# A change to a kernel

A Trainium2 kernel in raw Bass. Each change is traced through the code before it is run; then its result is given, and at the end why.

## The inputs

From the reference program:

~~~python
D_MODEL = 1024
BATCH = 1
SEQ = 512
DEPTH = 2
CHUNK = 64
EPS = 1e-6
HEAD_DIM = 64
H_A = D_MODEL // (2 * HEAD_DIM)
A_PREV_CHUNKS = 8
MAX_REL_DIST = 256
H_B = D_MODEL // (2 * HEAD_DIM)
H_B_KV = H_B // 4
B_WINDOW = 128
B_PREV_CHUNKS = B_WINDOW // CHUNK
ATTN_PROJ = 3 * H_A * HEAD_DIM + H_B * HEAD_DIM + 2 * H_B_KV * HEAD_DIM
D_INNER = 2 * D_MODEL
SSM_HEAD_DIM = 64
SSM_HEADS = D_INNER // SSM_HEAD_DIM
SSM_GROUPS = 4
SSM_STATE = 128
SSM_CONV = 4
SSD_CHUNK = 64
SSM_CONV_CH = D_INNER + 2 * SSM_GROUPS * SSM_STATE
SSM_PROJ = D_INNER + SSM_CONV_CH + SSM_HEADS
D_FF = ((8 * D_MODEL // 3 + 127) // 128) * 128
FFN_CONV = 3
N_A_LAYERS = DEPTH // 2
N_B_LAYERS = DEPTH - N_A_LAYERS
CONV_WIDTH = 31
DIFF_HEADS = 8
DIFF_HEAD_DIM = 64
DIFF_V_DIM = 2 * DIFF_HEAD_DIM
ROT_DIM = DIFF_HEAD_DIM // 4
ROPE_THETA = 500000.0
Q_BLOCK = 128
MEM_TOKENS = 256
MEM_HEADS = 4
MEM_HEAD_DIM = D_MODEL // MEM_HEADS
FFN_HIDDEN = -(-(8 * D_MODEL) // (3 * 256)) * 256
def setup_inputs(seed=0):
    out = dict(first_inputs(seed))
    for name, value in second_inputs(seed + 1).items():
        if name != "x":
            out[name + "_2"] = value
    return out
def setup_inputs(seed=0):
    import zlib
    import numpy as np
    out = dict(_drawn_inputs(seed))
    spreads = {}
    factors = {'q_norm_a': 7.153,
     'k_norm_a': 7.672,
     'q_norm_b': 5.0,
     'k_norm_b': 4.255,
     'ffn_conv_b': 3.245,
     'norm_mix_2': 5.823,
     'norm_mem_2': 8.0,
     'norm_ffn_2': 4.509,
     'norm_final_2': 25.63,
     'conv_b_pw1_2': 8.0,
     'conv_b_dw_2': 4.812,
     'conv_ln_g_2': 4.957,
     'conv_ln_b_2': 8.0,
     'conv_b_pw2_2': 5.491,
     'kv_norm_2': 6.828,
     'diff_lambda_q1_2': 3.634,
     'diff_lambda_k1_2': 7.067,
     'diff_lambda_k2_2': 7.846,
     'diff_subln_g_2': 170.124,
     'sinks': 64.0}
    for name, (base, spread) in spreads.items():
        noise = np.random.default_rng([zlib.crc32(name.encode()), seed]).standard_normal(out[name].shape)
        drawn = base * np.exp(spread * noise) if base else spread * noise
        out[name] = __import__('jax').numpy.asarray(drawn.astype(out[name].dtype))
    for name, factor in factors.items():
        out[name] = (out[name] * factor).astype(out[name].dtype)
    return out
~~~

## The kernel

This version passes the check below. Parts that the changes do not touch are left out, as marked.

~~~python
import math
from contextlib import ExitStack
import numpy as np
import concourse.bass as bass
from concourse import mybir
F32 = mybir.dt.float32
F32R = mybir.dt.float32r
BF16 = mybir.dt.bfloat16
I32 = mybir.dt.int32
ALU = mybir.AluOpType
ACT = mybir.ActivationFunctionType
AX_X = mybir.AxisListType.X
ds = bass.ds
P = 128
S = 512
D = 1024
KD = D // P
NT = S // P
# ... lines 19 to 25 left out
M = 256
CONVW = 31
RMS_EPS = 1e-6
LN_EPS = 1e-5
MASKED = -1e30
LAMBDA_INIT = 0.8 - 0.6 * math.exp(-0.3 * 1)
BANKS = 4
SLOTS = 4
SLAB = 8
PROB_LAG, TURN_LAG = 1, 3
PROBS = 4
# ... lines 37 to 70 left out
        self.per = len(self.slabs)
def plan(names):
    out, slab, chunk = {}, 0, 0
# ... lines 74 to 76 left out
        st = Stream(name, chunks, kc, slab, chunk)
# ... lines 78 to 81 left out
def each(eng, n, body, peel=0, tail=0, start=0):
    first = start + peel
# ... lines 84 to 100 left out
    def __init__(self, scores, nk, scale, sink=None, rel=None):
        self.scores, self.nk, self.scale, self.sink, self.rel = scores, nk, scale, sink, rel
# ... lines 103 to 110 left out
def build(nc, A, out, stages=ALL):
    ST = plan([n for s in stages for n in OF[s]])
    SLABS = sum(st.chunks * st.per for st in ST.values())
    nxt = {s: stages[i + 1] if i + 1 < len(stages) else None for i, s in enumerate(stages)}
    with ExitStack() as ctx:
        sems = {}
        def sem(name):
            if name not in sems:
                sems[name] = ctx.enter_context(nc.semaphore(name))
            return sems[name]
        base = (nc.sbuf_base + 63) // 64 * 64
        cursor = [base]
        high = [base]
        def sb(name, shape, dt=F32):
            t = nc.alloc_sbuf_tensor_at(name, [shape[0] if shape[0] > 1 else 1] + list(shape[1:]), dt, offset=cursor[0])
            n = int(np.prod(shape[1:])) * (2 if dt == BF16 else 4)
            cursor[0] += (n + 31) // 32 * 32
            high[0] = max(high[0], cursor[0])
            assert cursor[0] <= nc.sbuf_usable_end, (name, cursor[0] - nc.sbuf_usable_end)
            return t
# ... lines 131 to 135 left out
        ident = sb("ident", [P, P])
        ones = sb("ones", [P, P])
        ident_b = sb("ident_b", [P, P], BF16)
        masks_b = sb("masks_b", [P, 3, P], BF16)
        eps = sb("eps", [P, 2])
        rstd = sb("rstd", [P, S])
        acc = sb("acc", [P, S])
        sq = sb("sq", [P, 2, S])
# ... lines 144 to 147 left out
        arena = cursor[0]
# ... lines 149 to 154 left out
        cursor[0] = arena
        oh = sb("oh", [P, KD, S], F32R)
        ol = sb("ol", [P, KD, S], F32R)
        a_prob_t = sb("a_prob_t", [P, PROBS, S])
        a_pt_t = sb("a_pt_t", [P, 2, S])
# ... lines 160 to 170 left out
        cursor[0] = arena
# ... lines 172 to 174 left out
        cursor[0] = a_common
# ... lines 176 to 179 left out
        cursor[0] = x_start
        m_hi = sb("m_hi", [P, KD, M], F32R)
        m_lo = sb("m_lo", [P, KD, M], F32R)
        m_in = sb("m_in", [P, KD, M])
        cursor[0] = a_common
        d_q = sb("d_q", [P, KD, S])
        d_k = sb("d_k", [P, KD, S])
        d_v = sb("d_v", [P, NT, D])
        cosine = sb("cosine", [P, S])
        sine = sb("sine", [P, S])
        rot = sb("rot", [P, P])
        freq = sb("freq", [P, 1])
# ... lines 192 to 200 stand in the diff
        c_u = sb("c_u", [P, 2, CONVW - 1 + S])
# ... lines 202 to 208 stand in the diff
        s_xbc = sb("s_xbc", [P, 24, S])
        s_acs_h = sb("s_acs_h", [32, S], F32R)
        s_acs_l = sb("s_acs_l", [32, S], F32R)
        s_one = sb("s_one", [32, 32], F32R)
        s_tok = sb("s_tok", [P, 3, NT, SSMH])
        s_el = sb("s_el", [P, NT, SSMH])
# ... lines 215 to 217 left out
        cursor[0] = arena
        s_dt = sb("s_dt", [32, 8, S])
        s_acs = s_dt[:, 6, :]
        cursor[0] = arena
# ... lines 222 to 224 left out
        cursor[0] = x_start
# ... lines 226 to 228 left out
        bank = [ctx.enter_context(nc.psum_tensor(f"bank{i}", [P, 512], F32)) for i in range(8)]
        NORM_BANK = bank[7]
        def col(name, c=0):
            return cols[:, ds(COL[name] + c, 1)] if not isinstance(c, int) else cols[:, COL[name] + c:COL[name] + c + 1]
# ... lines 233 to 250 left out
        a_score, a_max, a_exp, a_prob, a_turn, a_pt, a_pv, a_oh, a_ol = (
            sem(n) for n in ("a_score", "a_max", "a_exp", "a_prob", "a_turn", "a_pt", "a_pv", "a_oh", "a_ol"))
        cst_in, cst_ready, rel_in, rel_ready, rel_out = (
            sem(n) for n in ("cst_in", "cst_ready", "rel_in", "rel_ready", "rel_out"))
# ... lines 255 to 282 left out
        UNITS = {"attn": attn_units()}
        def mem_units():
            units, groups = [], []
            for h in range(KD // 2):
                first = len(units)
# ... lines 288 to 296 left out
        def diff_units():
            units, groups = [], []
            for h in range(KD):
                first = len(units)
# ... lines 301 to 308 left out
                groups.append((first, len(units), [h]))
            return units, groups
        UNITS["diff"] = diff_units()
        def kv_round(l):
            return 1 if l == 0 or "mem_kv0" not in ST else 2
        def c_steps(p):
            return (CONVW - CPE + 1) * p
        m_landed, m_half, m_split = sem("m_landed"), sem("m_half"), sem("m_split")
        r_rot, r_t, r_c, r_done = sem("r_rot"), sem("r_t"), sem("r_c"), sem("r_done")
# ... lines 318 to 324 stand in the diff
        c_msum, c_mrow, c_cent, c_csq, c_cacc, c_norm, c_silu = (
            sem(n) for n in ("c_msum", "c_mrow", "c_cent", "c_csq", "c_cacc", "c_norm", "c_silu"))
        s_tap, s_conv, s_xbc_done, s_v, s_e, s_tp, s_tokd, s_eld = (
            sem(n) for n in ("s_tap", "s_conv", "s_xbc_done", "s_v", "s_e", "s_tp", "s_tokd", "s_eld"))
        s_turn, s_copied, s_cbp, s_cbd, s_xw_d, s_xd_d, s_u, s_state = (
            sem(n) for n in ("s_turn", "s_copied", "s_cbp", "s_cbd", "s_xw_d", "s_xd_d", "s_u", "s_state"))
        s_bc, s_exp, s_mask, s_dec, s_cp, s_m, s_y, s_yb, s_yz, s_sq, s_sum, s_root, s_yn = (
            sem(n) for n in ("s_bc", "s_exp", "s_mask", "s_dec", "s_cp", "s_m", "s_y", "s_yb", "s_yz", "s_sq", "s_sum",
                             "s_root", "s_yn"))
        s_yh, s_yl, s_e0, s_zd = sem("s_yh"), sem("s_yl"), sem("s_e0"), sem("s_zd")
        s_split, s_rec = sem("s_split"), sem("s_rec")
# ... lines 336 to 360 left out
        def _(pool):
# ... lines 362 to 373 left out
            def split_stream(st, first=None):
                def turn(i, chunks, between=None):
                    for j in range(chunks):
                        for t, nb in enumerate(st.slabs):
                            o = j * st.per + t
                            if between is not None and o == SLOTS:
                                between()
                            s = st.slab0 + o
                            slot = s % SLOTS
                            n = slice(0, nb * P)
                            pool.wait_ge(w_half, s + 1 + i * 4 * st.per)
                            pool.tensor_tensor(w_lo[:, slot, n], w_raw[:, slot, n], w_hi[:, slot, n].bitcast(F32),
                                               ALU.subtract).then_inc(w_split, 1)
                turns = st.chunks // 4
                if first is not None:
                    turn(0, 4, first)
                with pool.Fori(0 if first is None else 1, turns) as i:
# ... lines 391 to 396 stand in the diff
                pool.wait_ge(s_tokd, 2)
                for g in range(NGRP):
                    x = s_xt[:, g % 2, :, :].rearrange("p a (h d) -> p a h d", d=64)
                    xw = s_st[:, g % 2].rearrange("p a (h d) -> p a h d", d=64)
                    pool.wait_ge(s_copied, 5 * g + 4)
                    if g >= 2:
                        pool.wait_ge(s_y, 8 * (g - 1))
                    pool.tensor_tensor(xw, x[:, 0:NT - 1], by_head(s_tok[:, 2], g, NT - 1), ALU.mult).then_inc(s_xw_d, 1)
# ... lines 405 to 411 stand in the diff
            xs = [0]
            fs = [0]
            def gemm(st, hi, lo, n, ready, after=None, peel=0, tail=0, start=0, stop=None, after_i=None):
                def chunk(c, j, i):
                    b = bank[(st.chunk0 + j) % BANKS][:, 0:n]
                    pe.wait_ge(bank_free, st.chunk0 + c + 1)
                    k = 0
                    for t, nb in enumerate(st.slabs):
                        slot = (st.slab0 + j * st.per + t) % SLOTS
                        pe.wait_ge(w_split, SLOTS + st.slab0 + c * st.per + t + 1)
                        for q in range(nb):
                            if j == 0:
                                ready(k)
                            wh = w_hi[:, slot, q * P:(q + 1) * P]
                            wl = w_lo[:, slot, q * P:(q + 1) * P]
                            last = k == st.kc - 1
                            pe.matmul(b, wh, hi[:, k, 0:n], start=(k == 0), stop=False)
                            pe.matmul(b, wh, lo[:, k, 0:n], start=False, stop=False)
                            mm = pe.matmul(b, wl, hi[:, k, 0:n], start=False, stop=last)
                            k += 1
                        mm.then_inc(w_used, 1)
                    if after is not None:
                        after(c, j)
                    if after_i is not None:
                        after_i(c, j, i)
                each(pe, stop or st.chunks, chunk, peel, tail, start)
            def v_turn(src, v, new, n, bnk):
                pe.wait_ge(bank_free, new)
                pe.wait_ge(v_ready, v + 1)
                for t in range(n // P):
                    mm = pe.transpose(bnk[:, t * P:(t + 1) * P], src[:, t * P:(t + 1) * P], ident[:])
                mm.then_inc(v_turned, 1)
            def attention(units, groups, peers=1, out=None):
                U = len(units)
                u0, t0, g0, p0 = au[0], at[0], ag[0], ap[0]
# ... lines 447 to 449 left out
                for st_ in range(U + TURN_LAG + 1 if out is None else U + 7):
                    if out is not None and st_ - 6 in ends:
                        out(ends[st_ - 6])
                    if st_ < U:
# ... lines 454 to 459 left out
                        for n, (l, r, c0, w) in enumerate(u.scores):
                            mm = pe.matmul(b[:, c0:c0 + w], l, r, start=(n == 0), stop=(n == len(u.scores) - 1),
                                           skip_group_check=True)
                        mm.then_inc(a_score, 1)
                    r = st_ - TURN_LAG
                    if 0 <= r < U and (r + 1) % peers == 0:
# ... lines 466 to 470 left out
                        for kt in range(u.nk // P):
                            mm = pe.transpose(bank[3 + k % 2][:, kt * P:(kt + 1) * P], src[:, kt * P:(kt + 1) * P],
                                              ident[:])
                        mm.then_inc(a_turn, 1)
                    r = st_ - TURN_LAG - 1
                    if 0 <= r < U and (r + 1) % peers == 0:
                        u, k = units[r], r // peers
                        pe.wait_ge(a_pt, t0 + k + 1)
                        first = r - peers + 1
                        if first in group_of:
# ... lines 481 to 490 stand in the diff
                                           a_pt_t[:, k % 2, kt * P:(kt + 1) * P], start=(kt == 0),
                                           stop=(kt == nk - 1), skip_group_check=True)
                        mm.then_inc(a_pv, 1)
                au[0] += U
                at[0] += U // peers
                ag[0] += len(groups) * nch
            def attn():
# ... lines 498 to 508 left out
                def after(c, j):
# ... lines 510 to 523 left out
                attention(*UNITS["attn"])
                gemm(ST["attn_out"], oh, ol, S, lambda k: pe.wait_ge(a_ol, k + 1))
            vt, au, at, ag, ap = [0], [0], [0], [0], [0]
            rc = [0]
            def mem_kv(l, after=None):
                kv = ST[f"mem_kv{l}"]
                v0 = vt[0]
# ... lines 531 to 537 stand in the diff
                gemm(ST[f"mem_q{l}"], xh, xl, S, x_ready(KD * nrm[0]), first_sum, peel=4)
                pe.wait_ge(bank_free, BANKS + ST[f"mem_q{l}"].chunk0 + KD)
                pe.wait_ge(v_ready, 2 + vt[0])
                g0 = ag[0]
                attention(*UNITS["mem"])
                gemm(ST[f"mem_out{l}"], oh, ol, S, lambda k: pe.wait_ge(a_ol, g0 + k + 1))
            def diff():
                kv, q = ST["diff_kv"], ST["diff_q"]
# ... lines 546 to 558 left out
                def after(c, j):
                    first_sum(c, j)
                    if isinstance(c, int) and c == 0:
                        pe.wait_ge(tab_done, 1)
                    lagged(turn_rope(kv, d_k, 0), 7)(c, j)
                gemm(kv, xh, xl, S, x_ready(KD * nrm[0]), after, peel=4, stop=KD)
                gemm(kv, xh, xl, S, lambda k: None, lagged(fin_v, 15), start=KD)
                vt[0] += KD
                gemm(q, xh, xl, S, lambda k: pe.wait_ge(y_lo, k + 1), lagged(turn_rope(q, d_q, KD), 7))
                pe.wait_ge(r_done, 2 + 2 * KD)
                pe.wait_ge(v_ready, 2 + vt[0])
# ... lines 570 to 578 stand in the diff
                def conv(p, q):
                    pe.wait_ge(c_new, p + 1)
# ... lines 581 to 587 stand in the diff
                    first_sum(c, j)
                    if j == 3 and not (isinstance(c, int) and c == 3):
                        conv(2 * i - 2, 0)
                        conv(2 * i - 1, 1)
# ... lines 592 to 604 stand in the diff
            def ssm():
                st = ST["ssm_in"]
                acs_of = lambda c: slice(c * P, (c + 1) * P)
                def after(c, j):
                    first_sum(c, j)
                    if isinstance(c, int) and c == 3:
                        pe.wait_ge(s_v, 1)
                        for n, src in enumerate((s_dt[:, 0, :], s_acs, s_dt[:, 1, :])):
                            for t in range(NT):
                                pe.transpose(bank[4][:, (NT * n + t) * SSMH:(NT * n + t + 1) * SSMH], src[:, acs_of(t)],
                                             ident[0:32, 0:32])
                        pe.matmul(bank[4][:, 3 * P:4 * P], ones[0:32, :], s_dt[:, 2, 0:P], start=True, stop=True,
                                  skip_group_check=True).then_inc(s_tp, 1)
                gemm(st, xh, xl, S, x_ready(KD * nrm[0]), after, peel=4)
                pe.wait_ge(s_xbc_done, 24)
                def prepare(g, r):
                    if r < 4:
# ... lines 622 to 627 left out
                        for t in range(NT):
                            mm = pe.transpose(b[:, acs_of(t)], s_xbc[:, 8 + 4 * g + r, acs_of(t)], ident[:])
# ... lines 630 to 633 left out
                    for t in range(NT):
                        mm = pe.matmul(bank[4][:, acs_of(t)], s_xbc[:, g, acs_of(t)], s_xbc[:, 4 + g, acs_of(t)],
# ... lines 636 to 638 left out
                    for t in range(NT):
                        mm = pe.transpose(bank[5][:, acs_of(t)], s_xbc[:, g, acs_of(t)], ident[:])
# ... lines 641 to 734 left out
        def _(dve):
# ... lines 736 to 756 left out
            def residual(st, gain, bias=None):
                zero_acc()
                k0 = KD * nrm[0]
                def chunk(c, j, i):
                    b = bank[(st.chunk0 + j) % BANKS]
                    dve.wait_ge(w_used, SLOTS + st.slab0 + (c + 1) * st.per)
                    if bias is None:
                        dve.tensor_tensor(xt_(c), b[:], xt_(c), ALU.add).then_inc(bank_free, 1)
                    else:
                        dve.scalar_tensor_tensor(xt_(c), b[:], col(bias, c), xt_(c), ALU.add, ALU.add).then_inc(bank_free, 1)
                    dve.wait_ge(bank_free, BANKS + st.chunk0 + c + 1)
                    add_square(k0 + c, j)
                    split_x(c, k0 + c, gain)
                each(dve, KD, chunk)
            def step(ins):
                ins.then_inc(dve_step, 1)
                steps[0] += 1
                dve.wait_ge(dve_step, steps[0])
            def attention(units, groups, peers=1, out=None, lam=None):
                U = len(units)
# ... lines 777 to 783 stand in the diff
                    if s_ < U:
                        u, cs = units[s_], slice(s_, s_ + 1)
                        dve.wait_ge(a_score, u0 + s_ + 1)
                        step(dve.reduce_max(a_stat[:, 0, cs], bank[s_ % 3][:, 0:u.nk], AX_X))
                        if u.sink is None:
                            dve.tensor_scalar(a_stat[:, 1, cs], a_stat[:, 0, cs], -u.scale, None, ALU.mult)\
                                .then_inc(a_max, 1)
                        else:
                            step(dve.tensor_scalar(a_stat[:, 0, cs], a_stat[:, 0, cs], u.scale, u.sink,
# ... lines 793 to 796 left out
                    if 0 <= r < U:
# ... lines 798 to 807 left out
                        else:
                            step(dve.tensor_scalar(a_stat[:, 4, cs], a_stat[:, 4, cs], lam, None, ALU.mult))
                            first = a_prob_t[:, (r - 1) % PROBS, 0:u.nk]
# ... lines 811 to 825 left out
            def value(st, c, j, v, n, scaled):
                dve.wait_ge(w_used, SLOTS + st.slab0 + c + 1)
                if not isinstance(v, int) or v >= 2:
                    dve.wait_ge(v_turned, v - 1)
                b = bank[(st.chunk0 + j) % BANKS][:, 0:n]
                if scaled:
                    dve.tensor_tensor(v_tmp[:, j % 2, 0:n], b, rstd[:], ALU.mult).then_inc(bank_free, 1)
                else:
                    dve.tensor_copy(v_tmp[:, j % 2, 0:n], b).then_inc(bank_free, 1)
            def mem_kv(l):
# ... lines 836 to 843 stand in the diff
                        dve.tensor_copy(m_k[:, c, :], bank[(kv.chunk0 + c) % BANKS][:, 0:M]).then_inc(bank_free, 1)
                    else:
                        value(kv, c, c % 4, v0 + c - KD, M, False)
                return chunk
            def mem(l, s):
                q = ST[f"mem_q{l}"]
                norm_recip()
                def query(c, j, i):
                    dve.wait_ge(w_used, SLOTS + q.slab0 + c + 1)
# ... lines 853 to 867 left out
            def diff(s):
                kv, q = ST["diff_kv"], ST["diff_q"]
# ... lines 870 to 893 left out
                def heads(st, dst, r0):
                    def chunk(c, j, i):
                        dve.wait_ge(w_used, SLOTS + st.slab0 + c + 1)
                        dve.tensor_tensor(row(dst, c), bank[(st.chunk0 + j) % BANKS][:], rstd[:], ALU.mult)\
                            .then_inc(bank_free, 1)
                        lagged(lambda c, j: rope(st, dst, r0, c, j), -1)(c, j)
# ... lines 900 to 902 left out
                each(dve, 2 * KD, lambda c, j, i: value(kv, c, j, v0 + c - KD, S, True), start=KD, peel=4)
                vt[0] += KD
                for c in range(KD):
                    dve.wait_ge(y_hi, c + 1)
                    dve.scalar_tensor_tensor(xl[:, c, :], xt[:, c, :], col("norm_mix2_1", c),
                                             xh[:, c, :].bitcast(F32), ALU.mult, ALU.subtract).then_inc(y_lo, 1)
                each(dve, KD, heads(q, d_q, KD))
                dve.wait_ge(r_done, 2 + 2 * KD)
# ... lines 911 to 936 stand in the diff
                norm_recip()
                t = lambda n: s_dt[:, n, :]
                def softplus_and_sums():
                    dve.wait_ge(w_used, SLOTS + st.slab0 + 1)
                    dve.tensor_tensor(t(0), bank[st.chunk0 % BANKS][0:32, :], rstd[0:32, :], ALU.mult).then_inc(bank_free, 1)
                    dve.wait_ge(bank_free, BANKS + st.chunk0 + 1)
                    step(dve.tensor_scalar(t(0), t(0), col("ssm_dtb")[0:32], None, ALU.add))
# ... lines 944 to 1065 left out
            def conf(s):
# ... lines 1067 to 1083 left out
                with dve.Fori(0, KD // 2) as i:
# ... lines 1085 to 1090 left out
                    for n in range(nst):
                        for q in range(2):
                            p, tap = 2 * i + q, CPE + n
                            w, src, y = col("dw_w", CONVW * p + tap), c_u[:, q, tap:tap + S], row(c_y, p)
                            if n == 0:
                                dve.tensor_scalar(y, src, w, col("dw_b", p), ALU.mult, ALU.add).then_inc(c_step, 1)
                            else:
                                dve.wait_ge(c_step, k0 + 2 * n + q - 1)
                                dve.scalar_tensor_tensor(y, src, w, y, ALU.mult, ALU.add).then_inc(c_step, 1)
                    for q in range(2):
                        p = 2 * i + q
                        dve.wait_ge(c_pe, 2 + p + 1)
                        dve.wait_ge(c_step, k0 + 2 * nst - 1 + q)
                        dve.tensor_tensor(row(c_y, p), bank[5 + q][:], row(c_y, p), ALU.add).then_inc(c_out, 1)
                    for q in range(2):
                        dve.wait_ge(c_out, 2 + 2 * i + q + 1)
                        if q:
                            dve.wait_ge(c_step, k0 + 2 * nst + 1)
# ... lines 1109 to 1129 stand in the diff
                    dve.wait_ge(a_oh, ag[0] + c + 1)
                    dve.tensor_tensor(ol[:, c, :], c_s[:, c % 2, :], oh[:, c, :].bitcast(F32), ALU.subtract)\
                        .then_inc(a_ol, 1)
                for c in range(KD):
# ... lines 1134 to 1143 stand in the diff
                st = ST["attn_in"]
                dve.wait_ge(rel_in, 16)
                step(dve.tensor_scalar(rel_row[:, 383:767], rel_row[:, 383:767], 8.0, None, ALU.mult))
                dve.tensor_copy(rel_row[:, 0:383], rel_row[:, 383:384].broadcast_to([8, 383])).then_inc(rel_ready, 1)
                norm_recip()
                def raw(c, j):
                    b = bank[(st.chunk0 + j) % BANKS]
                    dve.wait_ge(w_used, SLOTS + st.slab0 + c + 1)
# ... lines 1152 to 1157 left out
                    dve.tensor_tensor(dst, b[:], rstd[:], ALU.mult).then_inc(bank_free, 1)
# ... lines 1159 to 1170 left out
                def chunk(c, j, i):
                    raw(c, j)
                    if j >= 1:
                        fin(c - 1, j - 1)
                    if j == 3 or (isinstance(c, int) and c == 17):
                        fin(c, j)
# ... lines 1177 to 1224 left out
            dve.sem_inc(w_used, SLOTS)
# ... lines 1226 to 1231 left out
            dve.tensor_copy(ident_b[:], ident[:]).then_inc(cst_ready, 1)
# ... lines 1233 to 1236 left out
            each(dve, KD, start_chunk)
            if set(stages) & {"attn", "diff", "ssm"}:
                dve.wait_ge(cst_in, 16)
                dve.tensor_copy(masks_b[:], cst[:, 0:3 * P].rearrange("p (a n) -> p a n", a=3)).then_inc(cst_ready, 1)
                dve.tensor_copy(head_ones[:], cst[:, 3 * P:4 * P]).then_inc(cst_ready, 1)
                dve.tensor_copy(alibi_b[:], cst[:, 4 * P:].rearrange("p (a n) -> p a n", a=8)).then_inc(cst_ready, 1)
            nconv = 0
            for s in stages:
                if s == "attn":
                    attn(s)
                elif s.startswith("mem"):
                    mem(int(s[3]), s)
                elif s == "diff":
                    diff(s)
                elif s == "conf":
                    conf(s)
                elif s == "ssm":
# ... lines 1254 to 1265 left out
        def _(act):
# ... lines 1267 to 1273 left out
            def prepare_x(ready, k0, gain):
                def chunk(c, j, i):
                    ready(c)
                    act.wait_ge(x_acc, k0 + c - 1) if (not isinstance(c, int) or k0 + c > 1) else None
                    act.activation(sq[:, j % 2, :], xt_(c), ACT.Square).then_inc(x_sq, 1)
                    act.activation(xh_(c), xt_(c), ACT.Copy, scale=col(gain, c)).then_inc(x_hi, 1)
# ... lines 1280 to 1290 left out
            def residual(st, gain):
                k0 = KD * nrm[0]
                def chunk(c, j, i):
                    act.wait_ge(bank_free, BANKS + st.chunk0 + c + 1)
                    next_half(st, j, i)
                    body(c, j, i)
                body = prepare_x(lambda c: None, k0, gain)
                each(act, KD, chunk, peel=KD if st.slab0 + st.chunks * st.per == SLABS else 0)
            def norm_root(k=None):
                nrm[0] += 1
                act.wait_ge(nrm_sum, nrm[0])
                act.activation(root, NORM_BANK[:], ACT.Sqrt, scale=1.0 / D, bias=eps[:, 0:1]).then_inc(nrm_root, 1)
            def attention(units, groups, peers=1, out=None, oh_lag=4):
                U = len(units)
# ... lines 1305 to 1311 stand in the diff
                    if s_ < U:
                        u, cs = units[s_], slice(s_, s_ + 1)
                        act.wait_ge(a_max, u0 + s_ + 1)
                        if s_ >= PROBS:
                            act.wait_ge(a_turn, t0 + (s_ - PROBS) // peers + 1)
                        if u.sink is not None:
                            act.activation(a_stat[:, 3, cs], u.sink, ACT.Exp, bias=a_stat[:, 1, cs]).then_inc(a_aux, 1)
                        act.activation(a_prob_t[:, s_ % PROBS, 0:u.nk], bank[s_ % 3][:, 0:u.nk], ACT.Exp,
                                       bias=a_stat[:, 1, cs], scale=u.scale, accum_out=a_stat[:, 2, cs])\
                            .then_inc(a_exp, 1)
                        if u.rel is not None and s_ % NT == NT - 1 and u.rel + 2 < 8:
                            load_rel(u.rel + 2, u0 + s_ + 1)
                    r = s_ - TURN_LAG
                    if 0 <= r < U and (r + 1) % peers == 0:
                        u, k = units[r], r // peers
                        act.wait_ge(a_turn, t0 + k + 1)
                        if k >= 2:
                            act.wait_ge(a_pv, t0 + k - 1)
                        act.activation(a_pt_t[:, k % 2, 0:u.nk], bank[3 + k % 2][:, 0:u.nk], ACT.Copy)\
                            .then_inc(a_pt, 1)
                    if s_ - TURN_LAG - 1 in ends and out is None:
                        g, chunks = ends[s_ - TURN_LAG - 1]
                        last = groups[g][1]
                        act.wait_ge(a_pv, t0 + last // peers)
                        for ch in chunks:
                            act.activation(oh[:, ch, :], bank[5 + ch % 2][:], ACT.Copy).then_inc(a_oh, 1)
                au[0] += U
                at[0] += U // peers
                ag[0] += len(groups) * nch
# ... lines 1341 to 1349 left out
            def mem_kv(l, before):
                kv = ST[f"mem_kv{l}"]
                v0 = vt[0]
                vt[0] += KD
                act.wait_ge(w_used, SLOTS + before)
                act.dma_start(m_in[:], A["memt"]).then_inc(m_landed, 16)
                act.wait_ge(m_landed, 16 * kv_round(l))
                act.activation(m_hi[:], m_in[:], ACT.Copy).then_inc(m_half, 1)
                def chunk(c):
                    next_half(kv, c % 4, c // 4)
                    if c > KD:
                        value(m_v, v0 + c - KD - 1, c - KD - 1, (c - 1) % 4, M)
                    if c == 2 * KD - 1:
                        value(m_v, v0 + KD - 1, KD - 1, c % 4, M)
                return chunk
# ... lines 1365 to 1370 left out
            def diff(s):
                kv, q = ST["diff_kv"], ST["diff_q"]
# ... lines 1373 to 1388 left out
                def chunk(c, j, i):
                    next_half(kv, j, i)
                    lagged(lambda c, j: value(d_v, v0 + c - KD, c - KD, j, S), 15)(c, j)
                each(act, 2 * KD, chunk, start=KD)
                vt[0] += KD
                act.wait_ge(w_used, SLOTS + kv.slab0 + 2 * KD)
                for c in range(KD):
                    act.activation(xh[:, c, :], xt[:, c, :], ACT.Copy, scale=col("norm_mix2_1", c)).then_inc(y_hi, 1)
                each(act, KD, lambda c, j, i: next_half(q, j, i))
                chunk = mem_kv(1, q.slab0 + KD)
# ... lines 1399 to 1414 stand in the diff
                norm_root()
                t = lambda n: s_dt[:, n, :]
                act.activation(t(5)[:, 0:1], col("ssm_alog")[0:32], ACT.Exp).then_inc(s_e, 1)
                def taps(c, j, i):
                    act.wait_ge(bank_free, BANKS + st.chunk0 + c + 1)
                    next_half(st, j, i)
                    if isinstance(c, int) and c == 0:
                        act.wait_ge(s_e0, 1)
                        act.activation(t(1), t(1), ACT.Exp, scale=-1.0).then_inc(s_e, 1)
                        act.wait_ge(s_e0, 2)
                        for c in range(NT):
                            cs = slice(c * P, (c + 1) * P)
                            act.activation(t(1)[:, cs], s_acs[:, cs], ACT.Exp, scale=-1.0,
                                           bias=s_acs[:, (c + 1) * P - 1:(c + 1) * P]).then_inc(s_e, 1)
# ... lines 1429 to 1433 left out
                    act.activation(y, s_pad[:, 3:S + 3], ACT.Identity, scale=col("ssm_cw", 4 * q + 3),
                                   bias=col("ssm_cb", q)).then_inc(s_tap, 1)
# ... lines 1436 to 1459 left out
                for n in range(SSMH + 14 + 4):
# ... lines 1461 to 1466 left out
                    if 0 <= k < SSMH:
# ... lines 1468 to 1470 left out
                        for t in range(NT):
                            cs = slice(t * P, (t + 1) * P)
                            ins = act.activation(s_dk[:, k % 3, cs], bank[k % 2][:, cs], ACT.Exp,
                                                 bias=s_tok[:, 1, t, k:k + 1])
# ... lines 1475 to 1484 left out
                    for g in range(NGRP):
# ... lines 1486 to 1492 left out
                        if 0 <= q < 4:
                            f = 4 * g + q
                            act.wait_ge(s_yn, f + 1)
                            act.activation(yh[:, f, :], s_xbc[:, 8 + f, :], ACT.Copy).then_inc(s_yh, 1)
                residual(ST["ssm_out"], GAIN[nxt[s]])
            def conf(s):
                st = ST["pw1"]
                norm_root()
# ... lines 1501 to 1507 stand in the diff
                        next_half(st, j, i)
                    for q in range(2):
                        p = 2 * i + q
                        act.wait_ge(bank_free, BANKS + st.chunk0 + 2 * p + 2)
                        act.activation(c_g[:, q, :], c_g[:, q, :], ACT.Sigmoid, bias=col("pw1_b", 2 * p + 1))\
                            .then_inc(c_sig, 1)
                    for q in range(2):
                        diag(2 * i + q, q)
                turn(0)
# ... lines 1517 to 1522 stand in the diff
                    act.wait_ge(c_cent, c + 1)
# ... lines 1524 to 1534 stand in the diff
                        act.wait_ge(a_ol, ag[0] + c - 1)
                    act.activation(c_s[:, c % 2, :], c_y[:, c, :], ACT.Silu, scale=col("ln_g", c), bias=col("ln_b", c))\
# ... lines 1537 to 1546 stand in the diff
                if after is not None:
                    act.wait_ge(a_score, after)
                src = bass.AP(rel_dram, h * 767, [[1, P], [1, 640]])
                act.dma_start(rel[:, h % 2, :], src).then_inc(rel_buf[h % 2], 16)
            def attn(s):
# ... lines 1552 to 1555 left out
                def fin(c, j):
# ... lines 1557 to 1566 left out
                    act.activation(q_root_t[:, j % 2, :], bank[5 + j % 2][:], ACT.Sqrt, scale=1.0 / 64,
                                   bias=eps[:, 0:1]).then_inc(q_root, 1)
                def chunk(c, j, i):
                    if j >= 1:
                        fin(c - 1, j - 1)
                    act.wait_ge(bank_free, BANKS + st.chunk0 + c + 1)
                    if not (isinstance(c, int) and c >= 13):
                        if not isinstance(c, int) or c >= 2:
                            act.wait_ge(q_sum, c - 1)
                        act.activation(sq[:, j % 2, :], qk[:, ds(c, 1), :].rearrange("p a n -> p (a n)"),
                                       ACT.Square).then_inc(q_sq, 1)
                    next_half(st, j, i)
                    if j == 3 or (isinstance(c, int) and c == 17):
                        fin(c, j)
# ... lines 1581 to 1657 left out
    chunk = np.where((p < 64) & (m >= 64), MASKED, 0.0)
# ... lines 1659 to 1755 left out
~~~

## The check

Each version is built for the chip and then run in the instruction-level simulator with its race detector on. The run must end, and the outputs must be finite and agree with the reference within bounds. A version can fail by a data race, a semaphore race, a deadlock, NaN or inf, wrong values, a read of memory that it has not written, or a refusal by the build. The simulator fills memory that was never written with NaN and refuses most reads of bytes that still belong to an earlier tile. The race detector takes semaphore waits and drains, with what follows from them, as order. Queue order serves between TensorE's matmuls and transposes, except in the row-tile case below; on another engine it does not order a compute instruction's write after an earlier compute instruction's read, whatever the distance. It also counts as data races, when nothing orders them, two engines on one PSUM bank and 32-partition quadrant, reads included; two matmuls from different row tiles of one tiling mode into one bank and quadrant; and two Pool instructions in which different Q7 cores both read or both write the same 16 partitions, the cores being counted from each operand's start partition. A wait on an engine's compute instruction covers its earlier compute instructions. Most reads of SBUF or PSUM bytes last written under another tensor's name are refused, padding included.

## Change 1, to the kernel above

~~~diff
--- before.py
+++ after.py
@@ -192,9 +192,11 @@
         lam_v = d_q[:, 0, 0:256].rearrange("p (a n) -> p a n", a=4)
         lam_t = d_q[:, 1, 0:128].rearrange("p (a n) -> p a n", a=2)
         lam_e = sb("lam_e", [P, 4])
+        o_r = sb("o_r", [P, NT * KD])
+        o_diag = a_pt_t
         pos_i = d_v[:, 0, 0:S].bitcast(I32)
         d_t = d_v[:, 1:3, 0:S]
-        CPE = 8
+        CPE = 9
         cursor[0] = a_common
         c_y = sb("c_y", [P, KD, S])
         cursor[0] = behind_m
@@ -202,7 +204,8 @@
         c_mean = sb("c_mean", [P, S])
         c_a = sb("c_a", [P, 2, S])
         c_g = sb("c_g", [P, 2, S])
-        c_diag = a_prob_t[:].rearrange("p a (b n) -> p a b n", b=4)
+        cursor[0] = arena
+        c_diag = sb("c_diag", [P, 2, CPE, P])
         c_s = a_pt_t
         cursor[0] = arena
         s_z = sb("s_z", [P, KI, S])
@@ -318,7 +321,7 @@
         y_hi, y_lo = sem("y_hi"), sem("y_lo")
         tab_in, tab_pos, tab_red, tab_sin, tab_done = (sem(n) for n in ("tab_in", "tab_pos", "tab_red", "tab_sin", "tab_done"))
         lam_in, lam_sum, lam_exp = sem("lam_in"), sem("lam_sum"), sem("lam_exp")
-        o_rec = sem("o_rec")
+        o_dia, o_bc = sem("o_dia"), sem("o_bc")
         o_raw, o_sq, o_sum, o_root, o_new = (sem(n) for n in ("o_raw", "o_sq", "o_sum", "o_root", "o_new"))
         c_gate, c_sig, c_new, c_dia, c_pe, c_step, c_out = (
             sem(n) for n in ("c_gate", "c_sig", "c_new", "c_dia", "c_pe", "c_step", "c_out"))
@@ -391,6 +394,11 @@
                     turn(i, 4)
                 if st.chunks % 4:
                     turn(turns, st.chunks % 4)
+            def memory_lower(l):
+                def do():
+                    pool.wait_ge(m_half, kv_round(l))
+                    pool.tensor_tensor(m_lo[:], m_in[:], m_hi[:].bitcast(F32), ALU.subtract).then_inc(m_split, 1)
+                return do
             def by_head(t, g, n):
                 return t[:, 0:n, 8 * g:8 * g + 8].unsqueeze(3).broadcast_to([P, n, 8, 64])
             def ssm_weights():
@@ -405,7 +413,8 @@
                     pool.wait_ge(s_xw_d, g + 1)
                     pool.tensor_tensor(x, x, by_head(s_tok[:, 0], g, NT), ALU.mult).then_inc(s_xd_d, 1)
             for st in ST.values():
-                split_stream(st, ssm_weights if st.name == "ssm_out" else None)
+                split_stream(st, {"ssm_out": ssm_weights, "mem_kv0": memory_lower(0),
+                                  "mem_kv1": memory_lower(1)}.get(st.name))
         @block.tensor
         def _(pe):
             nrm = [0]
@@ -481,10 +490,7 @@
                             g, chunks = group_of[first]
                             held = g * nch + nch - 2
                             if held > 0:
-                                if out is None:
-                                    pe.wait_ge(a_ol, g0 + held)
-                                else:
-                                    pe.wait_ge(o_raw, held)
+                                pe.wait_ge(a_ol, g0 + held) if out is None else pe.wait_ge(o_raw, held)
                         nk = u.nk // P
                         for v, kt, ch, lo, hi, t in u.pv:
                             mm = pe.matmul(bank[5 + ch % 2][lo:hi, t * P:(t + 1) * P], v,
@@ -531,7 +537,7 @@
                 def fin(c, j):
                     v_turn(v_tmp[:, j % 2, 0:M], v0 + c - KD, BANKS + kv.chunk0 + c + 1, M, bank[5 + j % 2])
                 pe.wait_ge(m_split, kv_round(l))
-                gemm(kv, m_hi, m_lo, M, lambda k: None, after, peel=4, stop=KD)
+                gemm(kv, m_hi, m_lo, M, lambda k: None, after, peel=KD, stop=KD)
                 gemm(kv, m_hi, m_lo, M, lambda k: None, lagged(fin, 15), start=KD)
                 vt[0] += KD
             def mem(l):
@@ -570,9 +576,18 @@
                 g0 = ag[0]
                 def out(g):
                     pe.wait_ge(o_sq, g + 1)
-                    pe.matmul(NORM_BANK[:], ones[:], sq[:, g % 2, :], start=True, stop=True).then_inc(o_sum, 1)
+                    for t in range(NT):
+                        mm = pe.matmul(NORM_BANK[:, NT * g + t:NT * g + t + 1], sq[:, g % 2, t * P:(t + 1) * P],
+                                       ones[:, 0:1], start=True, stop=True, skip_group_check=True)
+                    mm.then_inc(o_sum, 1)
+                def spread(g, j):
+                    pe.wait_ge(o_dia, g + 1)
+                    if g >= 2:
+                        pe.wait_ge(o_new, g - 1)
+                    pe.matmul(bank[4 + 3 * (g % 2)][:], ones[:], o_diag[:, g % 2, :], start=True, stop=True)\
+                        .then_inc(o_bc, 1)
                 attention(*UNITS["diff"], peers=2, out=out)
-                mem_kv(1)
+                mem_kv(1, spread)
                 gemm(ST["diff_out"], oh, ol, S, lambda k: pe.wait_ge(a_ol, g0 + k + 1))
             def conf():
                 st = ST["pw1"]
@@ -581,7 +596,7 @@
                     pe.wait_ge(c_dia, CPE * (p + 1))
                     pe.wait_ge(c_out, p + 1)
                     for n in range(CPE):
-                        mm = pe.matmul(bank[5 + q][:], c_diag[:, 2 * q + n // 4, n % 4, :], c_u[:, q, n:n + S],
+                        mm = pe.matmul(bank[5 + q][:], c_diag[:, q, n, :], c_u[:, q, n:n + S],
                                        start=(n == 0), stop=(n == CPE - 1))
                     mm.then_inc(c_pe, 1)
                 def after_i(c, j, i):
@@ -592,13 +607,15 @@
                 gemm(st, xh, xl, S, x_ready(KD * nrm[0]), None, peel=4, after_i=after_i)
                 conv(6, 0)
                 conv(7, 1)
-                pe.wait_ge(c_step, c_steps(KD))
-                pe.matmul(NORM_BANK[:], ones[:], acc[:], start=True, stop=True).then_inc(c_msum, 1)
-                def squares(c, j):
-                    if isinstance(c, int) and c == 2:
+                def sums(c, j):
+                    if c == 3:
+                        pe.wait_ge(c_step, c_steps(KD))
+                    elif c == 7:
                         pe.wait_ge(c_cacc, KD)
-                        pe.matmul(NORM_BANK[:], ones[:], acc[:], start=True, stop=True).then_inc(c_msum, 1)
-                mem_kv(0, squares)
+                    else:
+                        return
+                    pe.matmul(NORM_BANK[:], ones[:], acc[:], start=True, stop=True).then_inc(c_msum, 1)
+                mem_kv(0, sums)
                 gemm(ST["pw2"], oh, ol, S, lambda k: pe.wait_ge(a_ol, c_ol[0] + k + 1))
                 ag[0] += KD
             c_ol = ag
@@ -777,7 +794,7 @@
                 u0, t0, g0 = au[0], at[0], ag[0]
                 ends = {last: (g, chunks) for g, (_, last, chunks) in enumerate(groups)}
                 nch = len(groups[0][2])
-                for s_ in range(U + 5 if out is None else U + 13):
+                for s_ in range(U + 6):
                     for lag, do in out or ():
                         if s_ - lag in ends:
                             do(ends[s_ - lag][0])
@@ -836,8 +853,6 @@
                 kv = ST[f"mem_kv{l}"]
                 v0 = vt[0]
                 vt[0] += KD
-                dve.wait_ge(m_half, kv_round(l))
-                dve.tensor_tensor(m_lo[:], m_in[:], m_hi[:].bitcast(F32), ALU.subtract).then_inc(m_split, 1)
                 def chunk(c):
                     if c < KD:
                         dve.wait_ge(w_used, SLOTS + kv.slab0 + c + 1)
@@ -911,26 +926,37 @@
                 def raw(g):
                     dve.wait_ge(a_pv, a_pv0 + NT * (g + 1))
                     dve.tensor_copy(d_q[:, g, :], bank[5 + g % 2][:]).then_inc(o_raw, 1)
-                def recip(n):
-                    def do(g):
-                        dve.wait_ge(o_root, g + 1)
-                        part = rstd[:, n * 256:(n + 1) * 256]
-                        dve.reciprocal(part, part).then_inc(o_rec, 1)
-                    return do
+                def diagonal(g):
+                    if g >= 2:
+                        dve.wait_ge(o_bc, g - 1)
+                    r = o_r[:, NT * g:NT * g + NT].unsqueeze(2).broadcast_to([P, NT, P])
+                    dve.tensor_tensor(o_diag[:, g % 2, :].rearrange("p (a n) -> p a n", n=P),
+                                      ident[:].unsqueeze(1).broadcast_to([P, NT, P]), r, ALU.mult).then_inc(o_dia, 1)
                 def normed(g):
-                    dve.wait_ge(o_rec, 2 * g + 2)
-                    dve.scalar_tensor_tensor(d_q[:, g, :], d_q[:, g, :], col("subln"), rstd[:], ALU.mult, ALU.mult)\
-                        .then_inc(o_new, 1)
+                    dve.wait_ge(o_bc, g + 1)
+                    dve.scalar_tensor_tensor(d_q[:, g, :], d_q[:, g, :], col("subln"), bank[4 + 3 * (g % 2)][:],
+                                             ALU.mult, ALU.mult).then_inc(o_new, 1)
                 def lower(g):
                     dve.wait_ge(a_oh, g0 + g + 1)
                     dve.scalar_tensor_tensor(ol[:, g, :], d_q[:, g, :], 1.0 - LAMBDA_INIT, oh[:, g, :].bitcast(F32),
                                              ALU.mult, ALU.subtract).then_inc(a_ol, 1)
                 a_pv0, g0 = at[0], ag[0]
-                attention(*UNITS["diff"], peers=2, lam=lam_e[:, 3:4],
-                          out=((5, raw), (8, recip(0)), (9, recip(1)), (10, normed), (12, lower)))
+                attention(*UNITS["diff"], peers=2, lam=lam_e[:, 3:4], out=((5, raw),))
                 chunk = mem_kv(1)
-                for c in range(2 * KD):
+                dve.wait_ge(o_root, 1)
+                step(dve.reciprocal(o_r[:], o_r[:]))
+                diagonal(0)
+                for c in range(KD):
+                    if c + 1 < KD:
+                        diagonal(c + 1)
                     chunk(c)
+                    normed(c)
+                    if c:
+                        lower(c - 1)
+                for c in range(KD, 2 * KD):
+                    chunk(c)
+                    if c == KD:
+                        lower(KD - 1)
                 residual(ST["diff_out"], new_x(nxt[s]))
             def ssm(s):
                 st = ST["ssm_in"]
@@ -1109,21 +1135,19 @@
                         dve.tensor_tensor(acc[:], acc[:], row(c_y, 2 * i + q), ALU.add).then_inc(c_step, 1)
                     dve.wait_ge(c_step, k0 + 2 * nst + 2)
                 chunk = mem_kv(0)
+                for c in range(4):
+                    chunk(c)
                 dve.wait_ge(c_mrow, 1)
                 step(dve.memset(acc[:], 0.0))
-                for c in range(KD):
-                    dve.tensor_tensor(c_y[:, c, :], c_y[:, c, :], c_mean[:], ALU.subtract).then_inc(c_cent, 1)
+                for c in range(KD + 1):
+                    if c < KD:
+                        dve.tensor_tensor(c_y[:, c, :], c_y[:, c, :], c_mean[:], ALU.subtract).then_inc(c_cent, 1)
                     if c:
                         dve.wait_ge(c_csq, c)
-                        dve.wait_ge(c_cacc, c - 1)
+                        dve.wait_ge(c_cacc, c - 1) if c > 1 else None
                         dve.tensor_tensor(acc[:], acc[:], sq[:, (c - 1) % 2, :], ALU.add).then_inc(c_cacc, 1)
-                    if c >= 6:
-                        chunk(c - 6)
-                dve.wait_ge(c_csq, KD)
-                dve.wait_ge(c_cacc, KD - 1)
-                dve.tensor_tensor(acc[:], acc[:], sq[:, (KD - 1) % 2, :], ALU.add).then_inc(c_cacc, 1)
-                chunk(2)
-                chunk(3)
+                    if c % 2 and c < KD:
+                        chunk(4 + c // 2)
                 dve.wait_ge(c_mrow, 2)
                 step(dve.reciprocal(c_mean[:], c_mean[:]))
                 def low(c):
@@ -1134,10 +1158,8 @@
                     dve.tensor_tensor(c_y[:, c, :], c_y[:, c, :], c_mean[:], ALU.mult).then_inc(c_norm, 1)
                     if c:
                         low(c - 1)
-                    chunk(4 + c)
+                    chunk(KD + c)
                 low(KD - 1)
-                for c in range(12, 16):
-                    chunk(c)
                 ag[0] += KD
                 residual(ST["pw2"], new_x(nxt[s]), "pw2_b")
             def attn(s):
@@ -1305,7 +1327,7 @@
                 u0, t0, g0 = au[0], at[0], ag[0]
                 ends = {last: (g, chunks) for g, (_, last, chunks) in enumerate(groups)}
                 nch = len(groups[0][2])
-                for s_ in range(U + 5 if out is None else U + 12):
+                for s_ in range(U + 6):
                     for lag, do in out or ():
                         if s_ - lag in ends:
                             do(ends[s_ - lag][0])
@@ -1399,16 +1421,17 @@
                 def square(g):
                     act.wait_ge(o_raw, g + 1)
                     act.activation(sq[:, g % 2, :], d_q[:, g, :], ACT.Square).then_inc(o_sq, 1)
-                def rooted(g):
-                    act.wait_ge(o_sum, g + 1)
-                    act.activation(rstd[:], NORM_BANK[:], ACT.Sqrt, scale=1.0 / P, bias=eps[:, 1:2]).then_inc(o_root, 1)
                 def upper(g):
                     act.wait_ge(o_new, g + 1)
                     act.activation(oh[:, g, :], d_q[:, g, :], ACT.Copy, scale=1.0 - LAMBDA_INIT)\
                         .then_inc(a_oh, 1)
-                attention(*UNITS["diff"], peers=2, out=((5, square), (7, rooted), (11, upper)))
+                attention(*UNITS["diff"], peers=2, out=((5, square),))
+                act.wait_ge(o_sum, KD)
+                act.activation(o_r[:], NORM_BANK[:, 0:NT * KD], ACT.Sqrt, scale=1.0 / P, bias=eps[:, 1:2]).then_inc(o_root, 1)
                 for c in range(2 * KD):
                     chunk(c)
+                    if c < KD:
+                        upper(c)
                 residual(ST["diff_out"], GAIN[nxt[s]])
             def ssm(s):
                 st = ST["ssm_in"]
@@ -1501,7 +1524,7 @@
                 def diag(p, q):
                     act.wait_ge(c_pe, p + 1)
                     for n in range(CPE):
-                        act.activation(c_diag[:, 2 * q + n // 4, n % 4, :], ident[:], ACT.Copy,
+                        act.activation(c_diag[:, q, n, :], ident[:], ACT.Copy,
                                        scale=col("dw_w", CONVW * p + n)).then_inc(c_dia, 1)
                 def turn(i):
                     for j in range(4):
@@ -1517,6 +1540,8 @@
                 with act.Fori(1, KD // 2) as i:
                     turn(i)
                 chunk = mem_kv(0, st.slab0 + 2 * KD)
+                for c in range(4):
+                    chunk(c)
                 act.wait_ge(c_msum, 1)
                 act.activation(c_mean[:], NORM_BANK[:], ACT.Copy, scale=1.0 / D).then_inc(c_mrow, 1)
                 for c in range(KD):
@@ -1524,11 +1549,10 @@
                     if c >= 2:
                         act.wait_ge(c_cacc, c - 1)
                     act.activation(sq[:, c % 2, :], c_y[:, c, :], ACT.Square).then_inc(c_csq, 1)
-                for c in range(3):
-                    chunk(c)
+                    if c % 2:
+                        chunk(4 + c // 2)
                 act.wait_ge(c_msum, 2)
                 act.activation(c_mean[:], NORM_BANK[:], ACT.Sqrt, scale=1.0 / D, bias=eps[:, 1:2]).then_inc(c_mrow, 1)
-                chunk(3)
                 for c in range(KD):
                     act.wait_ge(c_norm, c + 1)
                     if c >= 2:
@@ -1537,10 +1561,7 @@
                         .then_inc(c_silu, 1)
                     act.wait_ge(c_silu, c + 1)
                     act.activation(oh[:, c, :], c_s[:, c % 2, :], ACT.Copy).then_inc(a_oh, 1)
-                    if c >= 1:
-                        chunk(3 + c)
-                for c in range(11, 16):
-                    chunk(c)
+                    chunk(KD + c)
                 ag[0] += KD
                 residual(ST["pw2"], GAIN[nxt[s]])
             def load_rel(h, after):
~~~

### Trace

**Step 1, the hunks.**
- Allocation, diff area: `o_r` [P,32] is added, `o_diag` names `a_pt_t`, and `CPE` goes 8 to 9.
- Allocation, conf area: `c_diag` becomes its own tensor [P,2,9,P] at `arena`, instead of a view of `a_prob_t`.
- Semaphores: `o_rec` goes; `o_dia` and `o_bc` come.
- Pool: `memory_lower(l)` writes `m_lo` and increments `m_split`; it is handed to `split_stream` as `first` for `mem_kv0` and `mem_kv1`.
- PE attention: a one-line rewrite of the `held` wait.
- PE `mem_kv`: first gemm `peel=KD`.
- PE diff: `out` sums into 4 columns per head; `spread` multiplies into banks 4 and 7; `mem_kv(1, spread)`.
- PE conf: conv indexes `c_diag[:, q, n, :]`; both sums move into `mem_kv(0, sums)`.
- DVE: attention length `U + 6`; the `m_lo` subtract and its `m_split` increment are removed; `diagonal`, `normed` and `lower` run among the kv chunks; the conf order changes.
- ACT: attention length, one `o_r` root, `upper(c)` per chunk, diag indexing, conf chunk order.

**Step 2, `c_diag` at `arena`.** Its size is 2*9*128*4 = 9216 bytes per partition. `oh` also starts at `arena` and holds 8*512*4 = 16384 bytes, so `c_diag` lies wholly over `oh`. Could ACT's first diag overwrite `oh` while PE still reads it for an earlier stage? `turn(0)` waits `bank_free` of pw1 chunks before `diag`. DVE raises those after pw1's `w_used`, which PE raises after its earlier matmuls, so the previous reads of `oh` are covered. Later ACT writes `oh[:, 0, :]` behind `c_norm` and `c_silu`. DVE reached `c_norm` only after `dve.wait_ge(c_pe, 2 + p + 1)` for p = 7, so the PE reads of `c_diag` are finished. The bytes are then read under the name `oh`, after `oh` writes them.

**Step 3, `CPE = 9`.** The DVE taps number 31 - 9 = 22 per chunk plus one add to `acc`, giving 23; `c_steps(p)` gives (31 - 9 + 1)p = 23p. ACT raises `c_dia` 9 times per p and PE waits `CPE * (p + 1)`: 9, 18, up to 72. The last tap index on PE is n = 8, inside the 9 planes. The start of `k0` is in omitted lines; the printed counts agree with each other.

**Step 4, the moved `m_lo`.** The removed DVE lines were
`dve.wait_ge(m_half, kv_round(l))` and `...ALU.subtract).then_inc(m_split, 1)`.
The wait that depends on them remains in PE: `pe.wait_ge(m_split, kv_round(l))`, which is 1 for l = 0. The only printed increment is now in `do()`. Does `do()` ever run?

`split_stream(st, first)` calls `turn(0, 4, first)`. Inside, with `o = j * st.per + t`, the hook is called at
`if between is not None and o == SLOTS:`
and `SLOTS = 4`.

**Step 5, `per` for the two kv streams.** The `Stream` constructor is partly left out, so `per` has to come from use. The kv stream contracts `m_hi` [P,KD,M], so kc is 8; `SLAB = 8` suggests one slab. PE increments `w_used` once per slab, and DVE waits `SLOTS + kv.slab0 + c + 1` for chunk c with no `per` factor, then reads the bank. `value` does the same. Those waits fit only `per` = 1.

Running the loop for `mem_kv0`, chunks = 4:
- j = 0: t = 0, o = 0.
- j = 1: o = 1.
- j = 2: o = 2.
- j = 3: o = 3.

The value 4 is never met. For `ssm_out`, the stream for which the hook was written, kc is 16 and `per` 2, so o runs 0 to 7 and the hook fires at o = 4. That explains why the old use works and this one does not.

**Step 6, other calls of the hook.** Following turns run under `pool.Fori(1, turns)` as `turn(i, 4)`, with `between` at its default None. The tail `turn(turns, st.chunks % 4)` passes none either. So `memory_lower(0)` and `memory_lower(1)` return functions that are never called: no Pool subtract is issued, `m_lo` is never written and `m_split` stays 0.

**Step 7, what stops.** In conf PE finishes pw1 and `conv(7, 1)`, enters `mem_kv(0, sums)` and waits for `m_split >= 1`. Pool can split the first four kv slabs, then waits for `w_half` of further slabs. ACT reaches the kv chunks and DVE sits in `chunk(0)`, waiting for `w_used` at `SLOTS + kv.slab0 + 1`, which only PE's kv matmuls raise. Nothing left can raise `m_split`. PE does not read the unwritten `m_lo`, because the wait holds it first. Could omitted lines preset `m_split`? With the old increments a preset would have let PE pass before `m_lo` was ready, so none is to be expected, but those lines are not printed.

**Step 8, conf sums.** With `peel=KD` every c below 8 is an integer, so `c == 3` and `c == 7` both match. DVE does chunks 0 to 3 before `c_mrow`, and chunk 7 at c = 7 before the eighth `c_cacc` at c = 8; PE has already raised chunk 7's `w_used` when `sums` waits. No cycle arises here.

**Step 9, diff.** Head g writes columns 4g to 4g+3 of bank 7, 32 in all. Each `start=True` clears bits, not data, as the Trainium skill's PSUM page states, so earlier columns survive. `spread(1)` overwrites bank 7 only after `o_dia`, which follows `o_root`, so ACT's root read is finished. `o_diag` is first written after `o_root`, after `o_sum` reaches 8, after all PE reads of `a_pt_t`. Reuse of `o_diag` waits `o_bc, g - 1`; reuse of banks 4 and 7 waits `o_new, g - 1`. `normed(c)` needs `o_bc` c + 1, which PE raises after chunk c. The attention ends fit: lag 5 reaches the last end at s_ = U + 5, inside `U + 6`. This part orders correctly, but `mem_kv(1)` has the same missing `m_split`.

**Step 10, operand rules and space.** The DVE `normed` has one tensor from PSUM and one from SBUF, plus a [P,1] scalar. `o_r` adds 128 bytes; the total cannot be formed from the printed lines.

**Step 11, weighing.** The uncalled hook is certain on every schedule and is met in conf, before diff. No earlier race or build refusal was found. The forecast is a hang: PE waits for ever on `m_split`, because `o == SLOTS` is never true for a stream of one slab per chunk.

Verdict before the run: it deadlocks (chance of passing: 3 in 100).

### Result

The version deadlocked.

~~~text
DeadlockException: Deadlock detected!
simulate(): machine quiescent with 17 timeline(s) still parked — deadlock:
  core 0 I-13772: parked on SemWait { wait: SyncWait { sync_type: semaphore, id: 106, ant_name: Some("w_used"), wait_mode: sem_ge_imm, wait_value: Some(240), wait_reg: None }, receive_overhead_ns: 7 }
  core 0 I-1867: parked on SemWait { wait: SyncWait { sync_type: semaphore, id: 105, ant_name: Some("w_half"), wait_mode: sem_ge_reg, wait_value: None, wait_reg: Some("Pool_tmp_1864") }, receive_overhead_ns: 35 }
  core 0 I-18798: parked on SemWait { wait: SyncWait { sync_type: semaphore, id: 106, ant_name: Some("w_used"), wait_mode: sem_ge_imm, wait_value: Some(240), wait_reg: None }, receive_overhead_ns: 8 }
[cut]
~~~

## Trying a fix

Steps 4 to 7 found this: `o == SLOTS` never holds for a kv stream. The cut message fits: Pool is parked on `w_half`, two timelines likely on kv matmuls through `w_used` 240; `m_split` is not shown. The hook must fire within four slabs.

~~~diff
--- before.py
+++ after.py
@@ -380,5 +380,5 @@
                         for t, nb in enumerate(st.slabs):
                             o = j * st.per + t
-                            if between is not None and o == SLOTS:
+                            if between is not None and o == min(SLOTS, chunks * st.per - 1):
                                 between()
                             s = st.slab0 + o
~~~

For both kv streams the hook now fires at o = 3, and for `ssm_out` still at 4. `m_half` needs only the preceding stream's matmuls, which Pool has already split, so no cycle appears. In diff `m_lo` may now be written during attention; `m_half` orders it behind the last reads of the old operands, though their addresses are partly left out. Conf and diff were never run past the hang, so a hidden fault is the main risk. Chance of passing: 80 in 100.

The patched version passed the check.

The pass confirms that calling `do()` at o = 3 cures the hang and that conf and diff then finish; the patched version was not run on a chip. The hook's place in `ssm_out` stays o = 4. Given up: each kv stream's fourth slab is split only after `m_lo`. The forecast's "needs only the preceding stream's matmuls" is false: ACT also waits `act.wait_ge(m_landed, 16 * kv_round(l))`. The printed hook calls show no other place to mend.

## Why change 1 failed

A wait whose only increment is never issued holds for ever, on any schedule; the rule comes from the code, and a chip would hang as well (not run). Before the change DVE issued the `m_lo` subtract and its increment unconditionally at the head of `mem_kv`, so no loop index decided whether they ran.

The trace in hindsight. The forecast was right, by the real cause. Steps 4 to 6 decided it and hold. Recounted: 2*9*128*4 = 9216, 23 per chunk in `c_steps`, `c_dia` up to 72, last end at U + 5.

Step 5 inferred `per` from the `w_used` waits, since the constructor is left out; the deadlock and the pass of the patched version support 1, because with 2 the old condition would have been met. Step 7's doubt about a preset of `m_split` was a guess; the deadlock settles that none helps. The first run stopped before diff, so it left step 9's orders untested; the patched version ran through them and the check found no fault there.

To carry over. When work is moved into a callback that fires at a fixed loop index, enumerate the indices for each stream that receives it; a stream with fewer slabs may never reach the index, and a wait that needs the callback's increment then hangs.
